# A change to a kernel

A Trainium2 kernel in raw Bass. Each change is traced through the code before it is run; then its result is given, and at the end why.

## The inputs

From the reference program:

~~~python
D_MODEL = 1024
BATCH = 1
SEQ = 256
DEPTH = 1
DEC_BATCH = 8
DEC_SEQ = 1
PAST_LEN = 2048
PAGE_SIZE = 128
LRU_WIDTH = D_MODEL
LRU_BLOCKS = 8
LRU_BLOCK = LRU_WIDTH // LRU_BLOCKS
CONV_WIDTH = 4
LRU_C = 8.0
RET_HEADS = 4
RET_DK = D_MODEL // RET_HEADS
RET_DV = 2 * RET_DK
RET_CHUNK = 128
ROPE_BASE = 10000.0
MEM_TOKENS = 256
MEM_HEADS = 4
MEM_DH = D_MODEL // MEM_HEADS
N_GROUPS = 4
EXP_PER_GROUP = 8
N_EXPERTS = N_GROUPS * EXP_PER_GROUP
EXP_FF = 512
TOP_K_IN_GROUP = 2
N_BRANCHES = 3
EPS = 1e-6
SPLITS = (LRU_WIDTH, LRU_WIDTH, RET_HEADS * RET_DK, RET_HEADS * RET_DK,
          RET_HEADS * RET_DV, RET_HEADS * RET_DV, MEM_HEADS * MEM_DH, N_BRANCHES * D_MODEL)
IN_WIDTH = sum(SPLITS)
kernel_name = 'hybrid_rglru_retention_memxattn_hmoe_step'
~~~

The reference program's inputs, by name, type and shape:

~~~text
x_prompt: float32 [1, 256, 1024]
x_sample: float32 [8, 1, 1024]
mem_prompt: float32 [1, 256, 1024]
state_conv: float32 [1, 8, 3, 1024]
state_lru: float32 [1, 8, 1024]
state_ret: float32 [1, 8, 4, 256, 512]
cache_mem_k: float32 [1, 8, 256, 4, 256]
cache_mem_v: float32 [1, 8, 256, 4, 256]
norm_mix: float32 [1, 1024]
norm_ffn: float32 [1, 1024]
norm_mem: float32 [1, 1024]
norm_final: float32 [1024]
w_in: float32 [1, 1024, 12288]
w_mem_kv: float32 [1, 1024, 2048]
conv_w: float32 [1, 4, 1024]
conv_b: float32 [1, 1024]
w_r: float32 [1, 8, 128, 128]
b_r: float32 [1, 1024]
w_i: float32 [1, 8, 128, 128]
b_i: float32 [1, 1024]
lru_lambda: float32 [1, 1024]
w_branch_lru: float32 [1, 1024, 1024]
w_branch_ret: float32 [1, 2048, 1024]
w_branch_mem: float32 [1, 1024, 1024]
w_out: float32 [1, 1024, 1024]
w_grp: float32 [1, 1024, 4]
b_grp: float32 [1, 4]
w_exp_router: float32 [1, 4, 1024, 8]
b_exp_router: float32 [1, 4, 8]
w_gate: float32 [1, 4, 8, 1024, 512]
w_up: float32 [1, 4, 8, 1024, 512]
w_down: float32 [1, 4, 8, 512, 1024]
~~~

## The kernel

This version passes the check below. Parts that the changes do not touch are left out, as marked.

~~~python
from contextlib import ExitStack
import numpy as np
import concourse.bass as bass
from concourse import mybir
F32 = mybir.dt.float32
BF16 = mybir.dt.bfloat16
I32 = mybir.dt.int32
ACT = mybir.ActivationFunctionType
ALU = mybir.AluOpType
AX = mybir.AxisListType
P = 128
D = 1024
KT = D // P
TP, NS = 256, 8
T = TP + NS
HEADS, DK, DV = 4, 256, 512
VT = HEADS * DV // P
EPS = 1e-6
EXPERTS, GROUPS, PER_GROUP, FF = 32, 4, 8, 512
# ... lines 20 to 26 stand in the diff
RING1 = 5
GAMMA = [float(1.0 - 2.0 ** (-5.0 - h)) for h in range(HEADS)]
# ... lines 29 to 32 left out
CH = {n: i for i, n in enumerate(["norm_mix", "norm_ffn", "norm_mem", "norm_final", "conv_b", "b_r", "b_i",
                                  "lam", "w0", "w1", "w2", "w3"])}
def shape_constants():
    f = np.float32
    half = DK // 2
# ... lines 38 to 48 left out
    for mt in range(2):
        kdec[:, mt, :] = np.exp((TP - 1 - (mt * P + p))[:, None] * log_g[None])
    valid = np.ones((P, TT))
    valid[T - 2 * P:, 2] = 0
# ... lines 53 to 59 stand in the diff
    for name, a in parts.items():
        at[name] = (off, off + a.shape[1])
        off += a.shape[1]
        cols.append(a.astype(f))
    return np.ascontiguousarray(np.concatenate(cols, axis=1)), at
# ... lines 65 to 68 left out
NROPE, NMASK = 2 * T, HEADS * 384
BUFFERS = {
# ... lines 71 to 130 left out
    "merged": (KT * T, "ga", "x2"),
# ... lines 132 to 167 stand in the diff
    def place(power):
        held = [(0, RING1 * CHUNK, 0, stage["end"]), (RING1 * CHUNK, 2 * RING * CHUNK, stage["ret"], stage["end"])]
        found = {}
        for name, (size, first, last) in sorted(
                BUFFERS.items(), key=lambda x: -x[1][0] * (stage[x[1][2]] - stage[x[1][1]] + 1) ** power):
# ... lines 173 to 225 left out
class Steps:
    def __init__(self, engine, default):
        self.engine, self.default, self.count, self.last = engine, default, {}, None
    def did(self, instruction, sem=None):
        sem = self.default if sem is None else sem
        if isinstance(sem, tuple):
            sem, count = sem
        else:
            count = self.count[id(sem)] = self.count.get(id(sem), 0) + 1
        instruction.then_inc(sem, 1)
        self.last = (sem, count)
    def settle(self):
        if self.last:
            self.engine.wait_ge(*self.last)
def build_program(nc, dram, outs, const_at):
    order = tensor_order()
    where, uses, turn = {}, [0] * 8, {"proj": 0, "side": 0}
    for task in order:
        kind = task[0]
        if kind in NO_PSUM:
            continue
        if kind in ("sc", "so"):
# ... lines 248 to 251 left out
        if kind in PROJECTIONS:
# ... lines 253 to 260 left out
    def wide(w, col, row=0):
# ... lines 262 to 268 left out
    for task in order:
        kind = task[0]
        if kind not in PROJECTIONS or task[1] % 2:
            continue
        c = task[1] // 2
        if kind in ("mk", "mv"):
# ... lines 275 to 286 left out
    NCH = len(chunks)
    ring_uses = [len(range(s, NCH, RING1)) if s < RING1 else 0 for s in range(RING)]
    with ExitStack() as ctx:
        place_of = place_buffers()
        arena = ctx.enter_context(nc.sbuf_tensor("arena", [P, ARENA], F32))
        def buf(name):
            at = place_of[name]
            return arena[:, at:at + BUFFERS[name][0]]
        def tiles(ap, n):
            return ap.rearrange("p (k n) -> p k n", k=n)
        ring = arena[:, 0:2 * RING * CHUNK]
        slot = tiles(ring, 2 * RING)
        const = buf("const")
        def k_(name):
            a, b = const_at[name]
            home, first = {"cos": ("rope", 0), "sin": ("rope", 0), "dmask": ("dmask", NROPE)}.get(
                name, ("const", NROPE + NMASK))
            return buf(home)[:, a - first:b - first]
        ident = k_("ident")
        ones = buf("ones")
        chan = buf("chan")
        cv = lambda name, kt: chan[:, CH[name] * KT + kt:CH[name] * KT + kt + 1]
        cvs = lambda name: chan[:, CH[name] * KT:(CH[name] + 1) * KT]
        xT = tiles(buf("xT"), KT)
        x_res = tiles(buf("x"), KT)
        xnT = tiles(buf("xnT"), KT)
        rstd = tiles(buf("rstd"), 2)
# ... lines 314 to 370 left out
        sq3 = tiles(buf("sq3"), KT)
# ... lines 372 to 382 stand in the diff
        tmpD = buf("tmpD")
# ... lines 384 to 401 stand in the diff
        sem = lambda name: ctx.enter_context(nc.semaphore(name))
        psum_full = [sem(f"psum_full_{b}") for b in range(8)]
        psum_free = [sem(f"psum_free_{b}") for b in range(8)]
        chunk_loaded = [sem(f"chunk_loaded_{s}") for s in range(2 * RING)]
        x_again = sem("x_again")
        mem_in, x_in, const_in, gate_in = sem("mem_in"), sem("x_in"), sem("const_in"), sem("gate_in")
        act_step, dve_step = sem("act_step"), sem("dve_step")
        pool_step = sem("pool_step")
        ones_set = sem("ones_set")
        squares = sem("squares")
# ... lines 412 to 420 left out
        x3_ready, eq_built, swish_mid = sem("x3_ready"), sem("eq_built"), sem("swish_mid")
# ... lines 422 to 431 left out
        o_normed, g_tanh, ret_ready = sem("o_normed"), sem("g_tanh"), sem("ret_ready")
# ... lines 433 to 443 stand in the diff
        hidT_full, hidT_ready = sem("hidT_full"), sem("hidT_ready")
        y_full, y_ready = sem("y_full"), sem("y_ready")
        scatter_full, scatter_added = sem("scatter_full"), sem("scatter_added")
        tiles03_used, down01_used = sem("tiles03_used"), sem("down01_used")
        pool_out = sem("pool_out")
        final_normed, final_sum, final_root = sem("final_normed"), sem("final_sum"), sem("final_root")
        row_full, logits_full, masks_ready, ranks_full = sem("row_full"), sem("logits_full"), sem("masks_ready"), sem("ranks_full")
        def states_stored(eng):
            for i in range(3):
                eng.wait_ge(st_out[i], 16 * len(range(i, 2 * NS, 3)))
            for i in range(2):
                eng.wait_ge(s_out[i], 16 * HEADS)
# ... lines 456 to 458 left out
        def read(eng, task):
            b, n = where[task]
            eng.wait_ge(psum_free[b], n + 1)
        def ps(task):
            return psum[:, where[task][0], :]
# ... lines 464 to 524 stand in the diff
                                   w[:, :, 256 * a:256 * a + 256], start=k == 0, stop=k == KT - 1)
# ... lines 526 to 564 stand in the diff
            sp.dma_start(const, dram["const"][:, NROPE + NMASK:]).then_inc(const_in, 16)
            sp.dma_start(chan, dram["chan"]).then_inc(const_in, 16)
            for h in range(2):
                sp.dma_start(memT[:, 4 * h:4 * h + 4], dram["memT"].rearrange("(k p) n -> p k n", p=P)[:, 4 * h:4 * h + 4]).then_inc(mem_in, 16)
            sp.dma_start(slot[:, 0, :].rearrange("p (k n) -> p k n", k=KT), chunks[0]).then_inc(chunk_loaded[0], 16)
            sp.dma_start(xT[:], dram["xT"].rearrange("(k p) n -> p k n", p=P)).then_inc(x_in, 16)
            for n in range(1, NCH):
                if n == 4:
                    sp.dma_start(wr, dram["w_r"].rearrange("n c d -> c n d")).then_inc(gate_in, 16)
                    sp.dma_start(wi, dram["w_i"].rearrange("n c d -> c n d")).then_inc(gate_in, 16)
# ... lines 575 to 581 stand in the diff
                    states_stored(sp)
                    sp.dma_start(x_res[:], dram["xT"].rearrange("(k p) n -> p k n", p=P)).then_inc(x_again, 16)
                if n >= RING1:
                    full(sp, last_task[n - RING1])
                sp.dma_start(slot[:, n % RING1, :].rearrange("p (k n) -> p k n", k=KT), chunks[n]).then_inc(
# ... lines 587 to 590 left out
            def expert_part(e, i):
                w = (wg, wu, wg, wu, wd, wd)[i]
                if i < 4:
                    lo = 4 * (i // 2)
                    return w[bass.ds(e, 1), :, lo:lo + 4, :].rearrange("a p k f -> p (a k) f")
                lo = 2 * (i - 4)
                return w[bass.ds(e, 1), :, lo:lo + 2, :].rearrange("a p k f -> p (a k) f")
            def into(s, i):
                return slot[:, s, :].rearrange("p (k n) -> p k n", k=4 if i < 4 else 2)
            sp.wait_ge(ret_ready, VT)
            states_stored(sp)
            for i in range(6):
                sp.dma_start(into(RING + i, i), expert_part(0, i)).then_inc(chunk_loaded[RING + i], 16)
            for i in range(6):
                if i < RING1:
# ... lines 606 to 633 stand in the diff
        def _(pool):
# ... lines 635 to 683 left out
            def v_broadcast(s):
# ... lines 685 to 687 left out
                pool.dma_start(v_row0[0:1, :], vs_rows[b:b + 1, hp * D:(hp + 1) * D]).then_inc(v_row_in, 16)
# ... lines 689 to 700 left out
            for s in range(2 * NS):
# ... lines 702 to 705 left out
                if s + 2 < 2 * NS:
                    v_broadcast(s + 2)
                    if s >= 1:
# ... lines 709 to 715 stand in the diff
                b, n = where[task]
                if n >= 1:
                    pe.wait_ge(psum_free[b], n)
            def end(task, mm):
                mm.then_inc(psum_full[where[task][0]], 1)
            def loaded(n):
                pe.wait_ge(chunk_loaded[n % RING1], 16 * (n // RING1 + 1))
# ... lines 723 to 742 left out
            def column_sums(task, src, n, cols):
                begin(task)
# ... lines 745 to 750 stand in the diff
            pe.wait_ge(ones_set, 1)
            for task in order:
# ... lines 753 to 755 left out
                if kind == "mem_sq":
                    pe.wait_ge(squares, 1)
                    column_sums(task, sq, KT, TP)
                elif kind == "x_sq":
                    pe.wait_ge(squares, 2)
# ... lines 761 to 774 left out
                elif kind in rhs_of:
# ... lines 776 to 781 left out
                    if task == ("mem_out", 0):
                        read(pe, ("pv", 3, 1))
# ... lines 784 to 790 stand in the diff
                    begin(task)
# ... lines 792 to 828 left out
                elif kind in ("r", "i"):
                    n = task[1]
                    pe.wait_ge(conv_done, 1)
                    pe.wait_ge(gate_in, 16 * 8)
# ... lines 833 to 848 left out
                elif kind == "spT":
                    pe.wait_ge(prob_normed, 2 * HEADS + 1)
# ... lines 851 to 935 left out
                elif kind == "on":
# ... lines 937 to 969 stand in the diff
        def _(act):
            steps = Steps(act, act_step)
            def run(out, in_, func, sem=None, **kw):
                steps.did(nc.scalar.activation(out, in_, func, **kw), sem)
# ... lines 974 to 979 left out
            for task in order:
# ... lines 981 to 1113 left out
                elif kind == "g":
                    i = task[1]
                    full(act, task)
# ... lines 1117 to 1177 stand in the diff
        def _(dve):
            V = nc.vector
            steps = Steps(dve, dve_step)
            did, settle = steps.did, steps.settle
            def v(instruction, sem=None):
                did(instruction, sem)
                settle()
            def bc(ap, shape):
                return ap.to_broadcast(list(shape))
# ... lines 1187 to 1191 left out
            for task in order:
# ... lines 1193 to 1381 left out
                elif kind == "x2_sq":
# ... lines 1383 to 1385 left out
                    for k in range(KT):
                        did(V.scalar_tensor_tensor(xnT[:, k, :], x_res[:, k, :], cv("norm_ffn", k), rstd[:, 0, :],
# ... lines 1388 to 1405 stand in the diff
            v(V.tensor_copy(lgt[0:T - 2 * P, 2:3, :], lgp[0:T - 2 * P, 2:3, 0:NLOG]))
            G, E8 = GROUPS, PER_GROUP
            c32, c8 = k_("count32"), k_("count8")
# ... lines 1409 to 1420 left out
            big = tiles(tmpD, TT)
# ... lines 1422 to 1455 left out
            rkp = psum[:, 3, 0:192].rearrange("p (t c) -> p t c", t=TT)[:, :, 0:EXPERTS]
# ... lines 1457 to 1462 stand in the diff
            oh_j = tmpA[:, OVER * EXPERTS:2 * OVER * EXPERTS].rearrange("p (j e) -> p j e", j=OVER)
            sh = (P, OVER, EXPERTS)
# ... lines 1465 to 1476 left out
            v(V.tensor_tensor(kj, c8, cx, ALU.subtract))
            v(V.tensor_scalar(kj, kj, float(SLOTS), float(SLOTS + 1), ALU.mult, ALU.add))
# ... lines 1479 to 1540 stand in the diff
    "ret_p": (HEADS, DK, DV), "ret_s": (NS, HEADS, DK, DV), "mem_k": (TP, D), "mem_v": (TP, D),
}
def kernel(**inputs):
# ... lines 1544 to 1552 left out
    arrays = {
        "const": const,
        "chan": f(np.concatenate(chan, axis=1)),
        "xT": f(np.concatenate([x["x_prompt"][0], x["x_sample"][:, 0]], axis=0).T),
        "memT": f(x["mem_prompt"][0].T),
# ... lines 1558 to 1564 stand in the diff
    for n in ("w_in", "w_mem_kv", "w_r", "w_i", "w_branch_lru", "w_branch_ret", "w_branch_mem", "w_out", "w_gate",
# ... lines 1566 to 1568 left out
    dram = {n: nc.dram_tensor(f"in_{n}", a.shape, F32, kind="ExternalInput").ap() for n, a in arrays.items()}
# ... lines 1570 to 1580 left out
~~~

## The check

Each version is built for the chip and then run in the instruction-level simulator with its race detector on. The run must end, and the outputs must be finite and agree with the reference within bounds. A version can fail by a data race, a semaphore race, a deadlock, NaN or inf, wrong values, a read of memory that it has not written, or a refusal by the build. The simulator fills memory that was never written with NaN and refuses most reads of bytes that still belong to an earlier tile.

## Change 1, to the kernel above

~~~diff
--- before.py
+++ after.py
@@ -20,7 +20,7 @@
 NLOG = GROUPS + EXPERTS
 SLOTS = 64
 OVER = (2 * T) // (SLOTS + 1)
-COLS = EXPERTS + OVER
+COLS = EXPERTS + OVER + 4
 TT = 3
 CHUNK = 2048
 RING = 6
@@ -53,7 +53,7 @@
     parts = {
         "cos": np.cos(ang), "sin": np.sin(ang), "dmask": mask.reshape(P, -1),
         "ident": np.eye(P), "kdec": kdec.reshape(P, -1), "before": (p[:, None] < p[None, :]).astype(f), "valid": valid,
-        "slot2": np.tile(np.arange(SLOTS), (P, 2)), "count32": np.tile(np.arange(EXPERTS), (P, 1)),
+        "slot": np.tile(np.arange(SLOTS), (P, 1)), "count32": np.tile(np.arange(EXPERTS), (P, 1)),
         "count8": np.tile(np.arange(OVER), (P, 1)),
     }
     at, cols, off = {}, [], 0
@@ -132,36 +132,37 @@
     "tgate": (KT * T, "gc", "x2"),
     "gt": (2 * T, "g", "g"),
     "sq2": (4 * T, "gb", "gb"),
-    "sq3": (KT * T, "route", "end"),
+    "sq3": (KT * T, "x2", "end"),
     "rout": (KT * NLOG, "load", "end"),
     "rbias": (NLOG, "load", "end"),
     "xr0": (TT * D // 2, "route", "end"),
     "xr1": (TT * D // 2, "route", "end"),
     "xr2": (TT * D // 2, "route", "end"),
-    "xres": (512, "route", "end"),
+    "xrow": (2 * 512, "route", "end"),
+    "xres": (2 * 512, "route", "end"),
+    "lgT": (T, "route", "end"),
+    "tables16": (P, "route", "end"),
     "lgt": (TT * NLOG, "route", "end"),
     "Rc": (TT * COLS, "route", "end"),
     "Wc": (TT * COLS, "route", "end"),
-    "M01": (TT * EXPERTS, "route", "end"),
-    "tmpA": (TT * OVER * EXPERTS, "route", "end"),
+    "M01": (TT * EXPERTS // 2, "route", "end"),
+    "tmpA": (2 * OVER * EXPERTS, "route", "end"),
     "tmpB": (TT * 64, "route", "end"),
     "tmpC": (TT * 64, "route", "end"),
     "tmpD": (TT * 64, "route", "end"),
     "ov": (512, "route", "end"),
-    "ints": (16, "route", "end"),
+    "ints": (24, "route", "end"),
     "eq": (TT * P, "route", "end"),
-    "Sw": (2 * TT * P, "route", "end"),
-    "Sb": (TT * SLOTS, "route", "end"),
+    "Sw": (TT * P, "route", "end"),
+    "Sb": (TT * P // 2, "route", "end"),
     "XgT": (2 * KT * SLOTS, "route", "end"),
-    "SwT": (2 * T, "route", "end"),
+    "SwT": (T, "route", "end"),
     "tg": (256, "route", "end"),
     "hid": (256, "route", "end"),
-    "hT": (256, "route", "end"),
-    "yS": (2 * D, "route", "end"),
-    "acc": (KT * T, "route", "end"),
+    "hT": (2 * 256, "route", "end"),
+    "yS": (D, "route", "end"),
+    "y_out": (KT * T, "route", "end"),
     "tmid": (256, "route", "end"),
-    "zero_row": (D, "route", "end"),
-    "hid_z": (8, "route", "end"),
 }
 def place_buffers():
     stage = {s: i for i, s in enumerate(STAGES)}
@@ -372,11 +373,14 @@
         rout = tiles(buf("rout"), KT)
         rbias = buf("rbias")
         xr = [buf(f"xr{i}").bitcast(BF16).rearrange("p (t d) -> p t d", t=TT) for i in range(3)]
-        xres = buf("xres")
+        xrow = tiles(buf("xrow"), 2)
+        xres = tiles(buf("xres"), 2)
+        lgT = buf("lgT")
+        ones16, before16 = (buf("tables16").bitcast(BF16)[:, a:a + P] for a in (0, P))
         lgt = tiles(buf("lgt"), TT)
         Rc = tiles(buf("Rc"), TT)
         Wc = tiles(buf("Wc"), TT)
-        M01 = tiles(buf("M01"), TT)
+        M01 = tiles(buf("M01").bitcast(BF16), TT)
         tmpA = buf("tmpA")
         tmpB = buf("tmpB")
         tmpC = buf("tmpC")
@@ -384,18 +388,16 @@
         ov = buf("ov")
         ints = buf("ints").bitcast(I32)
         eq = tiles(buf("eq"), TT)
-        Sw = buf("Sw").rearrange("p (a t s) -> p a t s", a=2, t=TT)
-        Sb = buf("Sb").bitcast(BF16).rearrange("p (a t s) -> p a t s", a=2, t=TT)
+        Sw = tiles(buf("Sw"), TT)
+        Sb = tiles(buf("Sb").bitcast(BF16), TT)
         XgT = buf("XgT").rearrange("p (a k s) -> p a k s", a=2, k=KT)
-        SwT = tiles(buf("SwT"), 2)
+        SwT = buf("SwT")
         tg = buf("tg")
         hid = buf("hid")
-        hT = buf("hT").rearrange("p (j a s) -> p j a s", j=2, a=2)
-        yS = tiles(buf("yS"), 2)
-        acc = tiles(buf("acc"), KT)
+        hT = buf("hT").rearrange("p (e j a s) -> p e j a s", e=2, j=2, a=2)
+        yS = buf("yS")
+        y_out = tiles(buf("y_out"), KT)
         tmid = buf("tmid")
-        zero_row = buf("zero_row")
-        hid_z = buf("hid_z")
         def diagonal(at, n):
             return arena[:, at:at + 64 * n].rearrange("p (k x) -> p k x", x=64)[:, :, 0:64:9]
         psum = ctx.enter_context(nc.psum_tensor("psum", [P, 8, 512], F32))
@@ -433,11 +435,11 @@
         branch_merged = sem("branch_merged")
         stored = sem("stored")
         lru_staged, conv_staged = sem("lru_staged"), sem("conv_staged")
-        x2_normed, x_split, routed_masks = sem("x2_normed"), sem("x_split"), sem("routed_masks")
-        row_high, row_rest, row_mid = sem("row_high"), sem("row_rest"), sem("row_mid")
+        x2_normed, rows_zero, tables_set = sem("x2_normed"), sem("rows_zero"), sem("tables_set")
+        row_high, row_rest, row_mid, row_low = sem("row_high"), sem("row_rest"), sem("row_mid"), sem("row_low")
+        logitsT_full, logitsT_ready = sem("logitsT_full"), sem("logitsT_ready")
         router_exp_in, router_exp = sem("router_exp_in"), sem("router_exp")
         routed = sem("routed")
-        scratch_dead = sem("scratch_dead")
         onehot_built, gather_full, scatterT_full = sem("onehot_built"), sem("gather_full"), sem("scatterT_full")
         tokens_ready, scatterT_ready = sem("tokens_ready"), sem("scatterT_ready")
         gate_up_full, gate_tanh, hid_ready = sem("gate_up_full"), sem("gate_tanh"), sem("hid_ready")
@@ -464,61 +466,68 @@
         def free_of(task):
             b, n = where[task]
             return psum_free[b], n + 1
-        XSQ = {"mem_sq": 1, "x_sq": 2}
+        SQUARES = 2 + HEADS
         last = {k: (k, n - 1) for k, n in (("mk", 8), ("mv", 8), ("mq", 8), ("ux", 8), ("uy", 8), ("q", 8), ("k", 8),
                                             ("v", 16), ("ga", 8), ("gb", 8), ("gc", 8))}
         n_state = lambda s: (s // 2, s % 2)
         def router_products(pe):
             pe.wait_ge(x2_normed, 1)
-            for t in range(TT):
+            for k in range(KT):
+                mm = pe.matmul(psum[0:NLOG, 3, 0:T], rout[:, k, :], xnT[:, k, :], start=k == 0, stop=k == KT - 1)
+            mm.then_inc(logitsT_full, 1)
+            for u in range(2 * TT):
+                t, k4 = divmod(u, 2)
                 n = min(P, T - t * P)
-                for k4 in range(2):
-                    u = 2 * t + k4
-                    if u >= 2:
-                        pe.wait_ge(row_rest, u - 1)
-                    for k in range(4):
-                        mm = pe.transpose(psum[0:n, u % 2, k * P:(k + 1) * P], xnT[:, 4 * k4 + k, t * P:t * P + n],
-                                          ident)
-                    mm.then_inc(row_full, 1)
-                for k in range(KT):
-                    pe.matmul(psum[0:n, 2, t * 64:t * 64 + NLOG], xnT[:, k, t * P:t * P + n], rout[:, k, :],
-                              start=k == 0, stop=False)
-                mm = pe.matmul(psum[0:n, 2, t * 64:t * 64 + NLOG], ones[0:1, 0:n], rbias[0:1, 0:NLOG],
-                               start=False, stop=True)
-            mm.then_inc(logits_full, 1)
+                if u >= 2:
+                    pe.wait_ge(row_high, u - 1)
+                for k in range(4):
+                    mm = pe.transpose(psum[0:n, u % 2, k * P:(k + 1) * P], xnT[:, 4 * k4 + k, t * P:t * P + n], ident)
+                mm.then_inc(row_full, 1)
+                if u == 1:
+                    pe.wait_ge(logitsT_ready, 1)
+                    for s in range(TT):
+                        m = min(P, T - s * P)
+                        mm = pe.transpose(psum[0:m, 2, s * 64:s * 64 + NLOG], lgT[0:NLOG, s * P:s * P + m],
+                                          ident[0:NLOG, 0:NLOG])
+                    mm.then_inc(logits_full, 1)
             pe.wait_ge(masks_ready, 1)
+            pe.wait_ge(tables_set, 2)
             for t in range(TT):
                 for s in range(t):
-                    pe.matmul(psum[:, 3, t * 64:t * 64 + EXPERTS], ones, M01[:, s, :], start=s == 0, stop=False)
-                pe.matmul(psum[:, 3, t * 64:t * 64 + EXPERTS], k_("before"), M01[:, t, :], start=t == 0, stop=True)
+                    pe.matmul(psum[:, 3, t * 64:t * 64 + EXPERTS], ones16, M01[:, s, :], start=s == 0, stop=False)
+                pe.matmul(psum[:, 3, t * 64:t * 64 + EXPERTS], before16, M01[:, t, :], start=t == 0, stop=True)
             for s in range(TT):
-                mm = pe.matmul(psum[:, 3, 192:192 + EXPERTS], ones, M01[:, s, :], start=s == 0, stop=s == TT - 1)
+                mm = pe.matmul(psum[:, 3, 192:192 + EXPERTS], ones16, M01[:, s, :], start=s == 0, stop=s == TT - 1)
             mm.then_inc(ranks_full, 1)
-        def gather(pe, g, half, built=1):
-            pe.wait_ge(onehot_built, g + built)
-            if not isinstance(g, int):
+        def gather(pe, g, half):
+            pe.wait_ge(onehot_built, g + (2 - half))
+            if not (isinstance(g, int) and g == 0):
                 pe.wait_ge(tokens_ready, g)
             for k in range(KT):
                 for t in range(TT):
                     for x in range(3):
                         mm = pe.matmul(psum[:, 0, k * SLOTS:(k + 1) * SLOTS], xr[x][:, t, k * P:(k + 1) * P],
-                                       Sb[:, half, t, :], start=t == 0 and x == 0, stop=t == TT - 1 and x == 2)
+                                       Sb[:, t, half * SLOTS:(half + 1) * SLOTS],
+                                       start=t == 0 and x == 0, stop=t == TT - 1 and x == 2)
             mm.then_inc(gather_full, 1)
-            if not isinstance(g, int):
-                pe.wait_ge(scatterT_ready, g + 1)
+        def scatter_matrix(pe, e0):
+            pe.wait_ge(scatterT_ready, e0 + 2)
             for t in range(TT):
                 n = min(P, T - t * P)
-                mm = pe.transpose(psum[:, 1, t * P:t * P + n], Sw[0:n, half, t, :], ident[0:n, 0:n])
-            mm.then_inc(scatterT_full, 1)
-        def gate_up(pe, e, g, half, lag):
+                mm = pe.transpose(psum[:, 1, t * P:t * P + n], Sw[0:n, t, :], ident[0:n, 0:n])
+            mm.then_inc(scatterT_full, 2)
+        def expert_loaded(pe, e0, s, half):
+            first = 0 if s >= RING else 16 * ring_uses[s]
+            pe.wait_ge(chunk_loaded[s], 8 * e0 + (first + 16))
+        def gate_up(pe, e0, half):
             base = RING if half == 0 else 0
-            pe.wait_ge(tokens_ready, g + 1)
-            pe.wait_ge(hid_ready, e + 1)
+            pe.wait_ge(tokens_ready, e0 + (half + 1))
+            pe.wait_ge(hid_ready, e0 + (half + 1))
             for k in range(KT):
                 s = base + 2 * (k // 4)
                 if k % 4 == 0:
                     for i in range(2):
-                        expert_loaded(pe, e, s + i, half, lag)
+                        expert_loaded(pe, e0, s + i, half)
                 w = slot[:, s:s + 2, :].rearrange("p a (k n) -> p a k n", k=4)[:, :, k % 4, :]
                 for a in range(2):
                     mm = pe.matmul(psum[64 * a:64 * a + SLOTS, 2, :], XgT[:, half, k, :],
@@ -526,39 +535,44 @@
                 if k == 3:
                     mm.then_inc(tiles03_used, 1)
             mm.then_inc(gate_up_full, 1)
-        def expert_loaded(pe, e, s, half, lag):
-            first = 0 if s >= RING else 16 * ring_uses[s]
-            if lag == 2:
-                pe.wait_ge(chunk_loaded[s], 8 * e + (first + 16 - 8 * half))
-            else:
-                pe.wait_ge(chunk_loaded[s], 16 * e + (16 + 16 * (EXPERTS // 2) - 16 * EXPERTS))
         def hidden_T(pe, e):
             pe.wait_ge(hid_ready, e + 2)
             pe.wait_ge(hidT_ready, e + 1)
             for j in range(2):
                 mm = pe.transpose(psum[:, 3, j * P:(j + 1) * P], hid[:, j * P:(j + 1) * P], ident)
             mm.then_inc(hidT_full, 1)
-        def down(pe, e, half, lag):
-            base = RING if half == 0 else 0
-            pe.wait_ge(hidT_ready, e + 2)
-            pe.wait_ge(y_ready, e + 1)
-            for i in range(2):
-                expert_loaded(pe, e, base + 4 + i, half, lag)
-                w = slot[:, base + 4 + i, :].rearrange("p (k n) -> p k n", k=2)
+        def down(pe, e0):
+            pe.wait_ge(hidT_ready, e0 + 3)
+            pe.wait_ge(y_ready, e0 + 2)
+            for f in range(4):
+                if f % 2 == 0:
+                    for half in range(2):
+                        expert_loaded(pe, e0, (RING if half == 0 else 0) + 4 + f // 2, half)
                 for dh in range(2):
-                    for a in range(2):
-                        mm = pe.matmul(psum[64 * a:64 * a + SLOTS, 4 + dh, :], hT[:, a, i, :],
-                                       w[:, a, dh * 512:(dh + 1) * 512], start=i == 0, stop=i == 1)
-                if i == 0:
-                    mm.then_inc(down01_used, 1)
-            mm.then_inc(y_full, 1)
-        def scatter(pe, n, g, half):
-            pe.wait_ge(y_ready, n + 1)
-            pe.wait_ge(scatterT_ready, g)
+                    for half in range(2):
+                        w = slot[:, (RING if half == 0 else 0) + 4 + f // 2, :].rearrange("p (k n) -> p k n", k=2)
+                        mm = pe.matmul(psum[64 * half:64 * half + SLOTS, 4 + dh, :], hT[:, half, f % 2, f // 2, :],
+                                       w[:, f % 2, dh * 512:(dh + 1) * 512], start=f == 0, stop=f == 3)
+                if f == 1:
+                    mm.then_inc(down01_used, 2)
+            mm.then_inc(y_full, 2)
+        def scatter(pe, e0):
+            pe.wait_ge(y_ready, e0 + 2)
+            pe.wait_ge(scatterT_ready, e0 + 2)
             for d in range(KT):
-                pe.wait_ge(scatter_added, n * KT + (d + 1))
-                pe.matmul(psum[:, 6 + d % 2, 0:T], yS[:, half, d * P:(d + 1) * P], SwT[:, half, :],
-                          start=True, stop=True).then_inc(scatter_full, 1)
+                pe.wait_ge(scatter_added, e0 * 4 + (d + 1))
+                pe.matmul(psum[:, 6 + d % 2, 0:T], yS[:, d * P:(d + 1) * P], SwT, start=True,
+                          stop=True).then_inc(scatter_full, 1)
+        def pair_products(pe, e0):
+            gate_up(pe, e0, 0)
+            scatter(pe, e0)
+            scatter_matrix(pe, e0)
+            hidden_T(pe, e0)
+            gate_up(pe, e0, 1)
+            gather(pe, e0 + 2, 0)
+            hidden_T(pe, e0 + 1)
+            gather(pe, e0 + 3, 1)
+            down(pe, e0)
         block = ctx.enter_context(nc.Block())
         @block.sync
         def _(sp):
@@ -575,7 +589,7 @@
                     sp.dma_start(sconv, dram["sconv"].rearrange("p (k j b) -> p k j b", k=KT, j=3)).then_inc(gate_in, 16)
                     sp.dma_start(slru, dram["slru"].rearrange("p (k b) -> p k b", k=KT)).then_inc(gate_in, 16)
                     sp.dma_start(rout, dram["router"].rearrange("(k p) n -> p k n", p=P)).then_inc(gate_in, 16)
-                    sp.dma_start(rbias[0:1, :NLOG], dram["rbias"]).then_inc(gate_in, 16)
+                    sp.dma_start(rbias[0:NLOG, 0:1], dram["rbias"]).then_inc(gate_in, 16)
                     sp.dma_start(buf("rope"), dram["const"][:, 0:NROPE]).then_inc(gate_in, 16)
                     sp.dma_start(buf("dmask"), dram["const"][:, NROPE:NROPE + NMASK]).then_inc(gate_in, 16)
                 if n == chunk_of[("g", 0)]:
@@ -606,28 +620,30 @@
                     full(sp, last_task[max(n for n in range(NCH) if n % RING1 == i)])
                 sp.dma_start(into(i, i), expert_part(1, i)).then_inc(chunk_loaded[i], 16)
             part_used = (tiles03_used, tiles03_used, gate_up_full, gate_up_full, down01_used, y_full)
+            def load_expert(e0, half, e):
+                base = RING if half == 0 else 0
+                for i in range(6):
+                    sp.wait_ge(part_used[i], e0 + (half - 1) if i < 4 else e0)
+                    sp.dma_start(into(base + i, i), expert_part(e, i)).then_inc(chunk_loaded[base + i], 16)
             with sp.Fori(1, EXPERTS // 2) as pair:
-                for j in range(2):
-                    e = sp.snap(pair * 2 + j)
-                    base = RING if j == 0 else 0
-                    for i in range(6):
-                        sp.wait_ge(part_used[i], e - 1)
-                        sp.dma_start(into(base + i, i), expert_part(e, i)).then_inc(chunk_loaded[base + i], 16)
+                e0 = sp.snap(pair * 2)
+                for half in range(2):
+                    load_expert(e0, half, sp.snap(pair * 2 + half))
             sp.wait_ge(routed, 1)
-            n_over = sp.value_load(ints[0:1, 0:1], min_val=0, max_val=OVER)
-            with sp.If(n_over > 0):
-                with sp.Fori(0, n_over) as j:
-                    e = sp.value_load(ints[0:1, bass.ds(j + 8, 1)], min_val=0, max_val=EXPERTS - 1)
-                    for i in range(6):
-                        sp.wait_ge(part_used[i], j + EXPERTS)
-                        sp.dma_start(into(RING + i, i), expert_part(e, i)).then_inc(chunk_loaded[RING + i], 16)
+            end = sp.value_load(ints[0:1, 0:1], min_val=EXPERTS, max_val=EXPERTS + OVER)
+            with sp.If(end > EXPERTS):
+                with sp.Fori(EXPERTS, end, 2) as e0:
+                    for half in range(2):
+                        e = sp.value_load(ints[0:1, bass.ds(e0 + (half + 8 - EXPERTS), 1)], min_val=0,
+                                          max_val=EXPERTS - 1)
+                        load_expert(e0, half, e)
             with sp.Else():
                 sp.nop()
             sp.nop()
             for q in range(4):
                 sp.wait_ge(final_normed, 2 * q + 2)
                 sp.dma_start(outs["y"].rearrange("(k p) n -> p k n", p=P)[:, 2 * q:2 * q + 2],
-                             acc[:, 2 * q:2 * q + 2]).then_inc(stored, 16)
+                             y_out[:, 2 * q:2 * q + 2]).then_inc(stored, 16)
             sp.wait_ge(stored, 16 * 4)
             sp.nop()
         @block.gpsimd
@@ -709,7 +725,29 @@
                         load_state(s + 2)
             states_stored(pool)
             pool.wait_ge(pool_out, 16 * n_stored)
-            nc.gpsimd.nop()
+            G = nc.gpsimd
+            pool.wait_ge(x2_normed, 1)
+            for x in xr:
+                G.memset(x[:, 2, :], 0.0).then_inc(rows_zero, 1)
+            G.memset(ones16, 1.0).then_inc(tables_set, 1)
+            G.tensor_copy(before16, k_("before")).then_inc(tables_set, 1)
+            for u in range(2 * TT):
+                t, k4 = divmod(u, 2)
+                n, c = min(P, T - t * P), slice(512 * k4, 512 * k4 + 512)
+                pool.wait_ge(row_high, u + 1)
+                if u >= 2:
+                    pool.wait_ge(row_mid, u - 1)
+                    pool.wait_ge(row_low, u - 1)
+                G.tensor_tensor(xres[0:n, u % 2, :], xrow[0:n, u % 2, :], xr[0][0:n, t, c], ALU.subtract).then_inc(
+                    row_rest, 1)
+                pool.wait_ge(row_mid, u + 1)
+                G.tensor_tensor(xr[2][0:n, t, c], xres[0:n, u % 2, :], xr[1][0:n, t, c], ALU.subtract).then_inc(
+                    row_low, 1)
+            G.memset(hid[:, 0:8], 0.0).then_inc(hid_ready, 1)
+            G.memset(hT[:, 0, 0, 0, 0:8], 0.0).then_inc(hidT_ready, 1)
+            G.memset(SwT, 0.0).then_inc(scatterT_ready, 2)
+            G.memset(yS, 0.0).then_inc(y_ready, 2)
+            G.memset(tg[:, 0:8], 0.0).then_inc(scatter_added, 2)
         @block.tensor
         def _(pe):
             def begin(task):
@@ -745,6 +783,9 @@
                 for k in range(n):
                     mm = pe.matmul(ps(task)[:, 0:cols], ones, src[:, k, 0:cols], start=k == 0, stop=k == n - 1)
                 end(task, mm)
+            def residual_squares(k):
+                pe.wait_ge(squares, SQUARES + k + 1)
+                return pe.matmul(ps(("x2_sq",))[:, 0:T], ones, sq3[:, k, :], start=k == 0, stop=k == KT - 1)
             rhs_of = {"mq": xnT, "ux": xnT, "uy": xnT, "q": xnT, "k": xnT, "v": xnT, "g": xnT, "ga": xnT,
                       "gb": xnT, "gc": xnT, "lru_out": uyT, "ret_out": oT, "mem_out": cT, "x2": merged}
             pe.wait_ge(const_in, 32)
@@ -784,7 +825,10 @@
                         read(pe, ("scT",))
                     if task == ("x2", 0):
                         pe.wait_ge(branch_merged, 2 * KT)
+                        begin(("x2_sq",))
                     project(task, rhs_of[kind])
+                    if kind == "x2" and task[1] >= 2:
+                        residual_squares(task[1] - 2)
                 elif kind == "mkT":
                     q = task[1]
                     read(pe, last["mk"])
@@ -937,33 +981,26 @@
                     pe.wait_ge(squares, 3 + task[1])
                     column_sums(task, sq2, 4, T)
                 elif kind == "x2_sq":
-                    pe.wait_ge(squares, 3 + HEADS)
-                    column_sums(task, sq3, KT, T)
+                    residual_squares(KT - 2)
+                    end(task, residual_squares(KT - 1))
                 else:
                     raise AssertionError(kind)
             router_products(pe)
+            pe.wait_ge(row_low, 2 * TT)
             gather(pe, 0, 0)
+            gather(pe, 1, 1)
             with pe.Fori(0, EXPERTS, 2) as e0:
-                for j in range(2):
-                    gate_up(pe, e0 + j, e0 + j, j, 2)
-                    scatter(pe, e0 + j, e0 + (j + 1), 1 - j)
-                    hidden_T(pe, e0 + j)
-                    gather(pe, e0 + (j + 1), 1 - j)
-                    down(pe, e0 + j, j, 2)
-            scatter(pe, EXPERTS, EXPERTS + 1, 1)
-            n_over = pe.value_load(ints[0:1, 0:1], min_val=0, max_val=OVER)
-            with pe.If(n_over > 0):
-                with pe.Fori(0, n_over) as j:
-                    gather(pe, j + (EXPERTS + 1), 0, 2)
-                    gate_up(pe, j + EXPERTS, j + (EXPERTS + 1), 0, 1)
-                    hidden_T(pe, j + EXPERTS)
-                    down(pe, j + EXPERTS, 0, 1)
-                    scatter(pe, j + (EXPERTS + 1), j + (EXPERTS + 3), 0)
+                pair_products(pe, e0)
+            end = pe.value_load(ints[0:1, 0:1], min_val=EXPERTS, max_val=EXPERTS + OVER)
+            with pe.If(end > EXPERTS):
+                with pe.Fori(EXPERTS, end, 2) as e0:
+                    pair_products(pe, e0)
             with pe.Else():
                 pe.nop()
             pe.nop()
-            pe.wait_ge(squares, 4 + HEADS)
+            scatter(pe, end)
             for k in range(KT):
+                pe.wait_ge(squares, SQUARES + KT + k + 1)
                 mm = pe.matmul(psum[:, 0, 0:T], ones, sq3[:, k, :], start=k == 0, stop=k == KT - 1)
             mm.then_inc(final_sum, 1)
         @block.scalar
@@ -1117,61 +1154,65 @@
                     if i >= 2:
                         act.wait_ge(ret_ready, i - 1)
                     run(gt[:, i % 2, :], ps(task)[:, 0:T], ACT.Tanh, g_tanh, scale=0.5)
+                elif kind == "x2":
+                    read(act, task)
+                    run(sq3[:, task[1], :], x_res[:, task[1], :], ACT.Square, squares)
                 elif kind == "x2_sq":
-                    read(act, ("x2", KT - 1))
-                    run(sq3, x_res, ACT.Square, squares)
                     norm_root(task, T, 0, D)
             def rows_of(u):
                 t, k4 = divmod(u, 2)
                 return min(P, T - t * P), t, slice(512 * k4, 512 * k4 + 512)
-            act.wait_ge(x_split, 1)
-            for u in range(2 * TT):
-                n, t, c = rows_of(u)
-                act.wait_ge(row_full, u + 1)
-                run(xr[0][0:n, t, c], psum[0:n, u % 2, :], ACT.Copy, row_high)
-                act.wait_ge(row_rest, u + 1)
-                run(xr[1][0:n, t, c], xres[0:n, :], ACT.Copy, row_mid)
+            for u in range(2 * TT + 1):
+                if u < 2 * TT:
+                    n, t, c = rows_of(u)
+                    act.wait_ge(row_full, u + 1)
+                    if u == 2 * (TT - 1):
+                        act.wait_ge(rows_zero, 3)
+                    if u >= 1:
+                        act.wait_ge(row_rest, u)
+                    run(xrow[0:n, u % 2, :], psum[0:n, u % 2, :], ACT.Copy)
+                    run(xr[0][0:n, t, c], psum[0:n, u % 2, :], ACT.Copy, row_high)
+                if u >= 1:
+                    n, t, c = rows_of(u - 1)
+                    act.wait_ge(row_rest, u)
+                    run(xr[1][0:n, t, c], xres[0:n, (u - 1) % 2, :], ACT.Copy, row_mid)
             act.wait_ge(router_exp_in, 1)
             run(tmpB[:, 0:TT * 8], tmpB[:, 0:TT * 8], ACT.Exp, router_exp)
-            run(yS[:, 1, :], zero_row, ACT.Copy)
-            run(hid_z, hid_z, ACT.Copy, hidT_ready)
-            run(SwT[:, 1, :], zero_row[:, 0:T], ACT.Copy, scatterT_ready)
-            run(tg[:, 0:8], zero_row[:, 0:8], ACT.Copy, y_ready)
             def take_tokens(g, half):
                 act.wait_ge(gather_full, g + 1)
                 run(XgT[:, half, :, :], psum[:, 0, :].rearrange("p (k s) -> p k s", k=KT), ACT.Copy, tokens_ready)
-                act.wait_ge(scatterT_full, g + 1)
-                run(SwT[:, half, :], psum[:, 1, 0:T], ACT.Copy, scatterT_ready)
             def chunk_tanh(e):
                 act.wait_ge(gate_up_full, e + 1)
                 act.wait_ge(hid_ready, e + 1)
                 run(tg, psum[:, 2, 0:256], ACT.Tanh, gate_tanh, scale=0.5)
-            def chunk_hidden(e):
+            def chunk_hidden(e, half):
                 act.wait_ge(hidT_full, e + 1)
-                run(hT, psum[:, 3, 0:256].rearrange("p (j a s) -> p j a s", j=2, a=2), ACT.Copy, hidT_ready)
-            def chunk_out(e, half):
-                act.wait_ge(y_full, e + 1)
-                run(yS[:, half, :], psum[:, 4:6, :], ACT.Copy, y_ready)
+                run(hT[:, half], psum[:, 3, 0:256].rearrange("p (j a s) -> p j a s", j=2, a=2), ACT.Copy, hidT_ready)
+            def pair_copies(e0):
+                chunk_tanh(e0)
+                act.wait_ge(scatterT_full, e0 + 2)
+                nc.scalar.activation(SwT, psum[:, 1, 0:T], ACT.Copy).then_inc(scatterT_ready, 2)
+                chunk_hidden(e0, 0)
+                chunk_tanh(e0 + 1)
+                take_tokens(e0 + 2, 0)
+                chunk_hidden(e0 + 1, 1)
+                take_tokens(e0 + 3, 1)
+                act.wait_ge(y_full, e0 + 2)
+                nc.scalar.activation(yS, psum[:, 4:6, :], ACT.Copy).then_inc(y_ready, 2)
             take_tokens(0, 0)
+            take_tokens(1, 1)
             with act.Fori(0, EXPERTS, 2) as e0:
-                for j in range(2):
-                    e = e0 + j
-                    chunk_tanh(e)
-                    chunk_hidden(e)
-                    take_tokens(e0 + (j + 1), 1 - j)
-                    chunk_out(e, j)
-            n_over = act.value_load(ints[0:1, 0:1], min_val=0, max_val=OVER)
-            with act.If(n_over > 0):
-                with act.Fori(0, n_over) as j:
-                    take_tokens(j + (EXPERTS + 1), 0)
-                    chunk_tanh(j + EXPERTS)
-                    chunk_hidden(j + EXPERTS)
-                    chunk_out(j + EXPERTS, 0)
+                pair_copies(e0)
+            end = act.value_load(ints[0:1, 0:1], min_val=EXPERTS, max_val=EXPERTS + OVER)
+            with act.If(end > EXPERTS):
+                with act.Fori(EXPERTS, end, 2) as e0:
+                    pair_copies(e0)
             with act.Else():
                 act.nop()
             act.nop()
-            act.wait_ge(x3_ready, 1)
-            run(sq3, acc, ACT.Square, squares)
+            for d in range(KT):
+                act.wait_ge(scatter_added, end * 4 + (d + 3))
+                nc.scalar.activation(sq3[:, d, :], x_res[:, d, :], ACT.Square).then_inc(squares, 1)
             act.wait_ge(final_sum, 1)
             run(rstd[:, 0, :], psum[:, 0, 0:T], ACT.Sqrt, final_root, scale=1.0 / D, bias=eps_col[:, 0:1])
         @block.vector
@@ -1388,18 +1429,11 @@
                                                    ALU.mult, ALU.mult), x2_normed if k == KT - 1 else None)
             settle()
             states_stored(dve)
-            for x in xr:
-                did(V.memset(x[:, 2, :], 0.0))
-            v(V.memset(zero_row, 0.0))
             v(V.memset(lgt, 0.0))
-            v(V.memset(hid_z, 0.0), x_split)
-            for u in range(2 * TT):
-                t, k4 = divmod(u, 2)
-                n, c = min(P, T - t * P), slice(512 * k4, 512 * k4 + 512)
-                dve.wait_ge(row_high, u + 1)
-                v(V.tensor_tensor(xres[0:n, :], psum[0:n, u % 2, :], xr[0][0:n, t, c], ALU.subtract), row_rest)
-                dve.wait_ge(row_mid, u + 1)
-                v(V.tensor_tensor(xr[2][0:n, t, c], xres[0:n, :], xr[1][0:n, t, c], ALU.subtract))
+            v(V.memset(Rc, -1.0))
+            v(V.memset(Wc, 0.0))
+            dve.wait_ge(logitsT_full, 1)
+            v(V.tensor_scalar(lgT[0:NLOG, :], psum[0:NLOG, 3, 0:T], rbias[0:NLOG, 0:1], None, ALU.add), logitsT_ready)
             dve.wait_ge(logits_full, 1)
             lgp = psum[:, 2, 0:192].rearrange("p (t c) -> p t c", t=TT)
             v(V.tensor_copy(lgt[:, 0:2, :], lgp[:, 0:2, 0:NLOG]))
@@ -1457,6 +1491,38 @@
             R32 = tmpD[:, 0:TT * EXPERTS].rearrange("p (t e) -> p t e", t=TT)
             v(V.scalar_tensor_tensor(R32, rkp, 1.0, M01, ALU.add, ALU.mult))
             v(V.tensor_scalar(Rc[:, :, 0:EXPERTS], R32, -1.0, None, ALU.add))
+            def build(g):
+                if not isinstance(g, int):
+                    dve.wait_ge(scatterT_full, g)
+                    dve.wait_ge(onehot_built, g)
+                col = slice(g, g + 2) if isinstance(g, int) else bass.ds(g, 2)
+                sh4 = (P, TT, 2, SLOTS)
+                four = lambda x: x.rearrange("p t (a s) -> p t a s", a=2)
+                V.tensor_tensor(four(eq), bc(k_("slot").unsqueeze(1).unsqueeze(1), sh4),
+                                bc(Rc[:, :, col].unsqueeze(3), sh4), ALU.is_equal).then_inc(eq_built, 2)
+                dve.wait_ge(eq_built, g + 2)
+                V.tensor_copy(Sb, eq).then_inc(dve_step, 1)
+                V.tensor_tensor(four(Sw), four(eq), bc(Wc[:, :, col].unsqueeze(3), sh4), ALU.mult).then_inc(
+                    onehot_built, 2)
+            def hidden(e):
+                dve.wait_ge(gate_tanh, e + 1)
+                V.scalar_tensor_tensor(tmid, tg, 1.0, psum[:, 2, 0:256], ALU.add, ALU.mult).then_inc(swish_mid, 1)
+                dve.wait_ge(swish_mid, e + 1)
+                V.tensor_tensor(hid, tmid, psum[:, 2, 256:512], ALU.mult).then_inc(hid_ready, 1)
+            def add_scattered(e0):
+                for d in range(KT):
+                    dve.wait_ge(scatter_full, e0 * 4 + (d + 1))
+                    V.tensor_tensor(x_res[:, d, :], x_res[:, d, :], psum[:, 6 + d % 2, 0:T], ALU.add).then_inc(
+                        scatter_added, 1)
+            def pair_vectors(e0):
+                hidden(e0)
+                dve.wait_ge(scatter_added, e0 * 4 + 2)
+                add_scattered(e0)
+                build(e0 + 2)
+                hidden(e0 + 1)
+            settle()
+            build(0)
+            dve.wait_ge(onehot_built, 2)
             cnt, ext, cum, exc, tm = (ov[:, 32 * i:32 * i + 32] for i in range(5))
             ej, cx, vj, kj = (ov[:, 160 + 8 * i:168 + 8 * i] for i in range(4))
             big = tmpA[:, 0:OVER * EXPERTS].rearrange("p (j e) -> p j e", j=OVER)
@@ -1479,62 +1545,31 @@
             for t in range(TT):
                 v(V.tensor_tensor(big, oh_j, bc(R32[:, t:t + 1, :], sh), ALU.mult))
                 v(V.tensor_reduce(vj, big, AX.X, ALU.add))
-                v(V.tensor_tensor(Rc[:, t, EXPERTS:COLS], vj, kj, ALU.subtract))
+                v(V.tensor_tensor(Rc[:, t, EXPERTS:EXPERTS + OVER], vj, kj, ALU.subtract))
                 v(V.tensor_tensor(big, oh_j, bc(Wc[:, t:t + 1, 0:EXPERTS], sh), ALU.mult))
-                v(V.tensor_reduce(Wc[:, t, EXPERTS:COLS], big, AX.X, ALU.add))
+                v(V.tensor_reduce(Wc[:, t, EXPERTS:EXPERTS + OVER], big, AX.X, ALU.add))
             v(V.tensor_scalar(ej, ej, float(EXPERTS - 1), None, ALU.min))
-            v(V.tensor_copy(ints[:, 0:8], cum[:, EXPERTS - 1:EXPERTS].to_broadcast([P, 8])))
-            v(V.tensor_copy(ints[:, 8:16], ej), routed)
-            v(V.memset(hid, 0.0), hid_ready)
-            v(V.memset(acc[:, 0:4, :], 0.0), scatter_added)
-            v(V.memset(acc[:, 4:8, :], 0.0), scatter_added)
-            def build(g, col, half):
-                if not isinstance(g, int):
-                    dve.wait_ge(onehot_built, g)
-                col = slice(col, col + 1) if isinstance(col, int) else bass.ds(col, 1)
-                sh3 = (P, TT, P)
-                V.tensor_tensor(eq, bc(k_("slot2").unsqueeze(1), sh3), bc(Rc[:, :, col], sh3),
-                                ALU.is_equal).then_inc(eq_built, 1)
-                dve.wait_ge(eq_built, g + 1)
-                V.tensor_copy(Sb[:, half, :, :], eq[:, :, 0:SLOTS]).then_inc(dve_step, 1)
-                V.tensor_tensor(Sw[:, half, :, :], eq, bc(Wc[:, :, col], sh3), ALU.mult).then_inc(onehot_built, 1)
-            def hidden(e):
-                dve.wait_ge(gate_tanh, e + 1)
-                V.scalar_tensor_tensor(tmid, tg, 1.0, psum[:, 2, 0:256], ALU.add, ALU.mult).then_inc(swish_mid, 1)
-                dve.wait_ge(swish_mid, e + 1)
-                V.tensor_tensor(hid, tmid, psum[:, 2, 256:512], ALU.mult).then_inc(hid_ready, 1)
-            def add_scattered(n):
-                for d in range(KT):
-                    dve.wait_ge(scatter_full, n * KT + (d + 1))
-                    V.tensor_tensor(acc[:, d, :], acc[:, d, :], psum[:, 6 + d % 2, 0:T], ALU.add).then_inc(
-                        scatter_added, 1)
-                dve.wait_ge(scatter_added, n * KT + (KT + 2))
-            settle()
-            build(0, 0, 0)
-            dve.wait_ge(onehot_built, 1)
-            build(1, 1, 1)
+            v(V.tensor_copy(ints[:, 8:16], ej))
+            v(V.tensor_tensor(vj, c8, bc(cum[:, EXPERTS - 1:EXPERTS], (P, OVER)), ALU.is_lt))
+            v(V.tensor_reduce(kj[:, 0:1], vj[:, 0:OVER:2], AX.X, ALU.add))
+            v(V.tensor_scalar(kj[:, 0:1], kj[:, 0:1], 2.0, float(EXPERTS), ALU.mult, ALU.add))
+            v(V.tensor_copy(ints[:, 0:1], kj[:, 0:1]), routed)
             with dve.Fori(0, EXPERTS, 2) as e0:
-                for j in range(2):
-                    hidden(e0 + j)
-                    add_scattered(e0 + j)
-                    build(e0 + (j + 2), e0 + (j + 2), j)
-            add_scattered(EXPERTS)
-            n_over = dve.value_load(ints[0:1, 0:1], min_val=0, max_val=OVER)
-            with dve.If(n_over > 0):
-                with dve.Fori(0, n_over) as j:
-                    dve.wait_ge(scatterT_full, j + (EXPERTS + 1))
-                    build(j + (EXPERTS + 2), j + EXPERTS, 0)
-                    hidden(j + EXPERTS)
-                    add_scattered(j + (EXPERTS + 1))
+                pair_vectors(e0)
+            end = dve.value_load(ints[0:1, 0:1], min_val=EXPERTS, max_val=EXPERTS + OVER)
+            with dve.If(end > EXPERTS):
+                with dve.Fori(EXPERTS, end, 2) as e0:
+                    pair_vectors(e0)
             with dve.Else():
                 dve.nop()
             dve.nop()
-            V.tensor_tensor(acc, acc, x_res, ALU.add).then_inc(x3_ready, 1)
+            dve.wait_ge(scatter_added, end * 4 + 2)
+            add_scattered(end)
             dve.wait_ge(final_root, 1)
             V.reciprocal(rstd[:, 0, :], rstd[:, 0, :]).then_inc(final_root, 1)
             dve.wait_ge(final_root, 2)
             for k in range(KT):
-                V.scalar_tensor_tensor(acc[:, k, :], acc[:, k, :], cv("norm_final", k), rstd[:, 0, :],
+                V.scalar_tensor_tensor(y_out[:, k, :], x_res[:, k, :], cv("norm_final", k), rstd[:, 0, :],
                                        ALU.mult, ALU.mult).then_inc(final_normed, 1)
 _OUTS = {
     "y": (D, T), "conv_keep": (NS, 2, D), "conv_new": (P, KT, 11), "lru": (P, KT, 9),
@@ -1558,7 +1593,7 @@
         "sconv": f(x["state_conv"][0].reshape(NS, 3, KT, P).transpose(3, 2, 1, 0).reshape(P, -1)),
         "slru": f(x["state_lru"][0].reshape(NS, KT, P).transpose(2, 1, 0).reshape(P, -1)),
         "router": f(np.concatenate([x["w_grp"][0], x["w_exp_router"][0].transpose(1, 0, 2).reshape(D, EXPERTS)], axis=1)),
-        "rbias": f(np.concatenate([x["b_grp"][0], x["b_exp_router"][0].reshape(-1)])[None]),
+        "rbias": f(np.concatenate([x["b_grp"][0], x["b_exp_router"][0].reshape(-1)])[:, None]),
         "state_conv": x["state_conv"][0], "state_ret": x["state_ret"][0],
         "cache_mem_k": x["cache_mem_k"][0], "cache_mem_v": x["cache_mem_v"][0],
     }
~~~

### Trace

1. Hunks in order.
- `COLS` goes from 40 to 44; the constant `slot2` becomes `slot`, 64 wide.
- Buffers: `sq3` lives from "x2". New are `xrow`, `lgT`, `tables16` and `y_out`; `xres` and `hT` double; `M01` and `Sb` are bf16; `Sw`, `SwT` and `yS` are single; `acc`, `zero_row` and `hid_z` go.
- New semaphores: `rows_zero`, `tables_set`, `row_low`, `logitsT_full`, `logitsT_ready`. `x_split`, `routed_masks` and `scratch_dead` go.
- PE: transposed logits in bank 3; row transposes wait on `row_high`; `pair_products` handles two experts.
- SP: `rbias` is a column; `load_expert`; loop bound `end`.
- Pool: new memsets, the row split, the seed increments.
- PE, ACT: squares per k-tile.
- ACT: the row loop is pipelined; `pair_copies`.
- DVE: the row split is removed; `build` handles a pair; scatter adds into `x_res`.

2. Row split, banks 0/1. PE overwrites bank `u % 2` after `row_high >= u - 1`, the second ACT copy of trip u-2. ScalarE is now the only reader, and the Trainium skill, PSUM — Partial Sum Buffer, gives its queue as strict FIFO. The `xrow` copy comes before the `row_high` copy, so the bank is free.

3. `xrow`, `xres`. ACT writes `xrow[u % 2]` after `row_rest >= u`, which covers Pool's read in trip u-2. Pool reads it after `row_high >= u + 1`, which follows the `xrow` copy on ACT. Pool rewrites `xres[u % 2]` after `row_mid` and `row_low >= u - 1`. Pool's second subtract reads `xres` after `row_mid >= u + 1`, and ACT raises that only after waiting `row_rest >= u + 1`, so it is ordered through ACT. Deadlock run: ACT trip 1 waits `row_rest 1`, Pool needs `row_high 1`, which is given; ACT then raises `row_mid 1`. Trip 6 raises `row_mid 6`. Nothing blocks.

4. `xr[...][:, 2, :]` memsets. ACT waits `rows_zero 3` at u=4 before writing t=2. Pool's write of `xr[2]` at t=2 waits `row_high 5`, which comes after that. PE gathers after `row_low 6`, which implies `row_mid 6`. Closed.

5. Pool's new writes into "route" buffers follow `x2_normed`, `states_stored(pool)` and `pool_out`. The old DVE memsets stood after `x2_normed` and `states_stored(dve)`. Overlaps depend on placement lines that are left out.

6. Bank 3. DVE reads the logits after `logitsT_full`. The rank matmuls come after PE's wait on `logitsT_ready`. The first write to bank 3 follows `x2_normed`; the earlier owner of the bank is set in lines left out. The rank matmuls wait `tables_set 2`, raised only by Pool. `masks_ready` and the write of bf16 `M01` are left out.

7. Seeds. Pool gives `hid_ready` 1, `hidT_ready` 1, `scatterT_ready` 2, `y_ready` 2, `scatter_added` 2. Question: can another increment meet these waits first?
- `hid_ready`: DVE's increment needs `gate_up_full 1`, and `gate_up(0,0)` waits `hid_ready 1`.
- `hidT_ready`: ACT needs `hidT_full 1`, behind `hidT_ready 1`.
- `scatter_added`: DVE waits `0*4 + 2` before its first add.
- `scatterT_ready`, `y_ready`: PE waits for 2 before either producer can run.
All seeds come first.

8. The last seed, `G.memset(tg[:, 0:8], 0.0).then_inc(scatter_added, 2)`. The other accesses to `tg` are ACT's `run(tg, psum[:, 2, 0:256], ACT.Tanh, ...)` and DVE's read in `hidden`. In the old code the seed write `run(tg[:, 0:8], zero_row[:, 0:8], ACT.Copy, y_ready)` ran on ACT, ahead of the tanh on the same queue. It is now on Pool. Question: what orders it before `chunk_tanh(0)`?
- ACT waits `gate_up_full >= 1` and `hid_ready >= 1`. `hid_ready 1` comes from the first of Pool's five memsets, four instructions before the `tg` memset.
- `gate_up_full 1` comes from `gate_up(0,0)`. PE's waits before it are `row_low 6`, `onehot_built 2`, `tokens_ready 1`, `hid_ready 1` and the chunk loads. PE's first wait on `scatter_added` is in `scatter`, which follows `gate_up` in `pair_products`.
- ACT's earlier waits, `gather_full 1` and `2`, follow `gather(pe, 0, 0)` and `gather(pe, 1, 1)`, and neither waits on `scatter_added`.
- DVE: `pair_vectors` calls `hidden(e0)` first and waits `scatter_added >= 2` only afterwards. `build(0)` has no such wait, so `onehot_built 2` carries nothing.
- SP's loads for experts 0 and 1 wait on `ret_ready`, `states_stored` and `full`, all earlier.
No printed chain runs from the `tg` memset to the first tanh. Pool's write of `tg[:, 0:8]` and ACT's write of `tg` are unordered, and so is DVE's read in `hidden(0)`. This is a write-write race on SBUF, met in pair 0.

9. The other seed writes. `hid[:, 0:8]` is written by DVE after `gate_tanh 1`, behind `hid_ready 1`. `hT` is written by ACT after `hidT_full 1`, behind `hidT_ready 1`. `SwT` and `yS` are read in `scatter(0)` after both waits for 2, and ACT rewrites them later. These four are ordered.

10. Pair loop counts.
- `scatter_full`: 8 per pair; pair e0 starts at `4*e0`, and DVE waits `4*e0 + d + 1`.
- PE waits `scatter_added >= 4*e0 + d + 1`; with the seed of 2 this is the add of d-2, the same bank.
- `scatter(e0)` reads `SwT` at `scatterT_ready e0 + 2`, the previous pair's matrix, and `yS` at `y_ready e0 + 2`.
- ACT overwrites `SwT` after `scatterT_full e0 + 2`, whose matmul follows the scatter matmuls.
- `build(e0 + 2)` waits `scatterT_full e0 + 2`. `Sb` was last read by the previous pair's gathers, earlier on PE.
- `scatter_matrix(e0)` reads `Sw` of `build(e0)`, covered by the gathers' wait `onehot_built`.
- `gather(g, 0)` waits g+2 and `gather(g + 1, 1)` waits g+2, consistent.
- `down` waits `hidT_ready e0 + 3`, the seed plus both halves.
- At e0=30 `build(32)` reads the overflow columns; at `end` = 40, `build(40)` reads columns 40–41 < 44, set to -1.
No cycle appears.

11. PSUM groups in `down`. The two halves use partitions 0–63 and 64–127 of banks 4 and 5, which are different quadrants, each with its own `start`. Legal. The f index is `2a + j`-ordered through `hT[:, half, f % 2, f // 2]` against slot `4 + f // 2`, row `f % 2`. Hidden column 256a + 128j belongs to k-tile 2a + j = f when a = f // 2 and j = f % 2, which matches.

12. Loads. `8 * e0 + first + 16` counts one load per pair per slot. For i<4, half 0 waits `e0 - 1` and half 1 waits `e0`, the previous pair's gate_up of the same half. For i≥4 the wait is `e0`, raised by 2 per `down`. Correct.

13. Squares. The PE waits are `6 + k + 1`, then `14 + k + 1`. The final ACT wait `end*4 + d + 3` is the add of d in the last scatter. `begin(("x2_sq",))` at `("x2", 0)` depends on the bank table, which is left out. `value_load` of `ints` on PE and ACT comes after waits chained behind DVE's `routed` step.

14. Space: buffers shrink overall, and the placement lines are left out.

15. Weighing. The only fault in the printed lines is step 8. It is structural: no semaphore path joins the two writes on any schedule, although in time the Pool memset will usually land first, so the values would be unharmed. The race detector should report it at the first `chunk_tanh`. A build refusal or a hang in unseen bank assignment remains possible but has no support in the printed code. The forecast is a data race on `tg`.

Verdict before the run: it fails with a data race (chance of passing: 22 in 100).

### Result

The version failed with a data race.

~~~text
RaceCondition: Single-core race (core 0)
READ(arena) without proper synchronization with prior op WRITE(arena) which is DVE instruction #402, but this READ is only synchronized with DVE instructions through #401.
Prior Instruction I-5265 : DVE TensorCopy wait:S[onehot_built]>=2 out=[dt.float32@arena_set+42240:[[53192, 128], [1, 32]]] in=[dt.float32@psum_set+1728:[[4096, 128], [1, 32]]]  update:S[dve_step]++1
Current Instruction I-5267 : DVE TensorScalarPtr wait:S[dve_step]>=245 out=[dt.float32@arena_set+42272:[[53192, 128], [1, 32]]] in=[dt.float32@arena_set+42240:[[53192, 128], [1, 32]], 64] op0=AluOpType.is_gt reverse0=False op1=AluOpType.bypass reverse1=False apply_transpose=False is_tensor_scalar_addr=False is_scalar_tensor_tensor=False is_tensor_tensor_scan=False negate_second_output=False  update:S[dve_step]++1
~~~

## Trying a fix

The message names DVE #402, the `TensorCopy` into 32 words at +42240 from PSUM word 1728 = 3*512 + 192, which fits `cnt`, and the next DVE instruction, which reads them behind `dve_step` >= 245. `Steps.did` counts its own increments, but `build(0)` raises `dve_step` by a bare `then_inc` on the `Sb` copy. The change moved `build(0)` ahead of the counted overflow steps, so the semaphore runs one ahead: 245 is reached by increments completed before #402. `settle` for the copy then guards nothing, nor does any later default one. A repair can count the `Sb` increment; passing it through `did` keeps `build(0)` early, and no later code waits on the count after the loop builds. No other printed `dve_step` increment bypasses the count. Step 8's separate `tg` fault is also mended: its memset moves before the `hid` seed that ACT awaits.

~~~diff
--- before.py
+++ after.py
@@ -744,9 +744,9 @@
                 G.tensor_tensor(xr[2][0:n, t, c], xres[0:n, u % 2, :], xr[1][0:n, t, c], ALU.subtract).then_inc(
                     row_low, 1)
+            G.memset(tg[:, 0:8], 0.0).then_inc(scatter_added, 2)
             G.memset(hid[:, 0:8], 0.0).then_inc(hid_ready, 1)
             G.memset(hT[:, 0, 0, 0, 0:8], 0.0).then_inc(hidT_ready, 1)
             G.memset(SwT, 0.0).then_inc(scatterT_ready, 2)
             G.memset(yS, 0.0).then_inc(y_ready, 2)
-            G.memset(tg[:, 0:8], 0.0).then_inc(scatter_added, 2)
         @block.tensor
         def _(pe):
@@ -1502,5 +1502,5 @@
                                 bc(Rc[:, :, col].unsqueeze(3), sh4), ALU.is_equal).then_inc(eq_built, 2)
                 dve.wait_ge(eq_built, g + 2)
-                V.tensor_copy(Sb, eq).then_inc(dve_step, 1)
+                did(V.tensor_copy(Sb, eq))
                 V.tensor_tensor(four(Sw), four(eq), bc(Wc[:, :, col].unsqueeze(3), sh4), ALU.mult).then_inc(
                     onehot_built, 2)
~~~

The reader of `cnt` should now wait for 246, which needs both the `Sb` copy and #402, and all later default counts rise by one with it. Loop builds count once at build time, but no later printed line settles on that count. The `tg` seed precedes `hid_ready` 1 on Pool, and `scatter_added` keeps its total. Space is unchanged. A fault in left-out routing lines, hidden by this early stop, is the main risk; a pass is likely. Chance of passing: 80 in 100.

The patched version passed the check.

The run confirms that counting the `Sb` increment cures the reported fault, with `build(0)` still early; the patched version was not run on a chip. The `tg` hunk was not tested alone, so that race is not proven. Both copies keep their place, and no overlap is given up beyond the other four seeds following the `tg` memset. "guards nothing" is too strong: each later default wait misses only the newest instruction. A separate semaphore for the `Sb` copy would also do.

## Why change 1 failed

The rule comes from the code: `Steps.did` counts increments of `dve_step` in Python, so an increment that bypasses it makes every later `settle()` on `dve_step` wait one short. Before the change, `build(0, 0, 0)` came after the last `v(...)` and `settle()`.

A chip is exposed too (not run): the Trainium skill, VectorE: DVE Perf Modes, measured stale reads between consecutive DVE ops with no semaphore.

The trace in hindsight. The outcome was reached by a wrong cause. Step 8 decided it with the Pool memset of `tg[:, 0:8]`; the message names two DVE instructions. Step 10 followed `build` but never counted its `dve_step` increment.

Step 15 is false twice. Against "The only fault in the printed lines is step 8", the uncounted increment and later `v(...)` calls are printed. Against "should report it at the first `chunk_tanh`", the report came at I-5267.

The `tg` race looks real from the code but was not run alone; the patched version lacks it, since its memset now precedes the `hid_ready` seed on Pool. The doubt about a build refusal or a hang is settled by the pass. Steps 5, 6, 13 and 14 rested in part on left-out lines.

To carry over. When a block is moved or added ahead of counted waits on an engine whose waits come from a Python-side counter, list every raw `then_inc` in it on the counted semaphore. Recount the first counted wait after the new position against the real semaphore value.
